# A change to a kernel

A Trainium2 kernel in raw Bass. Each change is traced through the code before it is run; then its result is given, and at the end why.

## The inputs

From the reference program:

~~~python
D_MODEL = 1024
BATCH = 1
SEQ = 1024
DEPTH = 1
CTX_LEN = 256
GRID_W = 64
CHUNK = 64
EPS = 1e-6
GLA_HEADS = 4
GLA_DK = 64
GLA_DV = 128
GLA_INNER = GLA_HEADS * GLA_DV
GLA_RANK = 16
GLA_GATE_NORM = 16.0
SSD_HEADS = 8
SSD_P = 64
SSD_N = 64
SSD_GROUPS = 2
SSD_INNER = SSD_HEADS * SSD_P
SSD_CONV_DIM = SSD_INNER + 2 * SSD_GROUPS * SSD_N
CONV_K = 3
D_MIX = GLA_INNER + SSD_INNER
D_FF = -(-8 * D_MODEL // (3 * 256)) * 256
PROJ_SIZES = (GLA_HEADS * GLA_DK, GLA_HEADS * GLA_DK, GLA_INNER, GLA_INNER, 2 * GLA_RANK,
              SSD_INNER, SSD_CONV_DIM, 2 * SSD_HEADS)
D_IN_PROJ = sum(PROJ_SIZES)
PROJ_SPLITS = tuple(int(s) for s in np.cumsum(PROJ_SIZES)[:-1])
DEPTH_2 = 2
N_META = 16
POOL_WIDTH = D_MODEL // 2
POOL_WINDOWS = (2, 4, 8, 16)
POOL_GROUPS = len(POOL_WINDOWS)
POOL_GROUP_DIM = POOL_WIDTH // POOL_GROUPS
N_HEADS = 8
QK_NOPE_DIM = 64
QK_ROPE_DIM = 32
QK_HEAD_DIM = QK_NOPE_DIM + QK_ROPE_DIM
V_HEAD_DIM = 64
MLA_WIDTH = N_HEADS * V_HEAD_DIM
def setup_inputs(seed=0):
    out = dict(first_inputs(seed))
    for name, value in second_inputs(seed + 1).items():
        if name != "x":
            out[name + "_2"] = value
    return out
def setup_inputs(seed=0):
    import zlib
    import numpy as np
    out = dict(_drawn_inputs(seed))
    spreads = {}
    factors = {'ctx': 2.94,
     'c_ctx': 4.583,
     'conv_b': 5.998,
     'gla_bg_f': 3.611,
     'gla_bg_b': 3.731,
     'meta_tokens_2': 6.7,
     'norm_gain_2': 8.0,
     'pool_scale_2': 8.0,
     'q_a_norm_gain_2': 8.0,
     'kv_a_norm_gain_2': 8.0,
     'w_q_b_2': 3.538,
     'q_norm_gain_2': 8.0,
     'k_norm_gain_2': 8.0}
    for name, (base, spread) in spreads.items():
        noise = np.random.default_rng([zlib.crc32(name.encode()), seed]).standard_normal(out[name].shape)
        drawn = base * np.exp(spread * noise) if base else spread * noise
        out[name] = __import__('jax').numpy.asarray(drawn.astype(out[name].dtype))
    for name, factor in factors.items():
        out[name] = (out[name] * factor).astype(out[name].dtype)
    return out
~~~

## The kernel

This version passes the check below. Parts that the changes do not touch are left out, as marked.

~~~python
import concourse.bass as bass
from concourse import mybir
from contextlib import ExitStack
ALU = mybir.AluOpType
ACT = mybir.ActivationFunctionType
AX = mybir.AxisListType
F32 = mybir.dt.float32
F32R = mybir.dt.float32r
BF16 = mybir.dt.bfloat16
I32 = mybir.dt.int32
NCTX, NLAT, NT = 256, 1024, 1280
NM = 16
# ... lines 13 to 27 left out
UNITS = {
# ... lines 29 to 43 left out
def offsets(name):
    off, out = 0, []
# ... lines 46 to 172 left out
        free = [self.leave[b + i] for i in range(n) if self.leave[b + i] is not None]
# ... lines 174 to 179 left out
        self.S, self.H, self.L, self.land, self.hi, self.lo, self.aps = S, H, L, land, hi, lo, aps
        self.seq, self.half, self.by, self.last, self.count = [], [], {}, {}, 0
# ... lines 182 to 212 left out
def sp_weights(e, W, upto):
    while W.sp_u <= min(upto, len(W.seq) - 1):
# ... lines 215 to 218 left out
        off = offsets(name)[0][i]
# ... lines 220 to 238 left out
def dve_weights(e, W, upto):
    while W.lo_u <= min(upto, len(W.seq) - 1):
# ... lines 241 to 244 left out
        hi, lo = W.halves(u)
# ... lines 246 to 251 left out
def pe_gemm(e, W, bank, psum, key, name, units, rhs, nch, N, done, count, M=128):
    bs = [bank.take((key, ci), count, key, ci) for ci in range(nch)]
    k0 = UNITS[name][units[0]][0]
# ... lines 255 to 260 left out
        for ci, (b, free) in enumerate(bs):
# ... lines 262 to 291 left out
def mixer(K):
    nc, I, W, bank, psum, C, R, P = K.nc, K.I, K.W, K.bank, K.psum, K.C, K.R, K.P
    mod, aff, idb, eps = K.mod, K.aff, K.idb, K.eps
# ... lines 295 to 297 left out
    def sb(st, name, shape, dt=F32, side="left"):
        return st.enter_context(nc.sbuf_tensor(name, shape, dt, side=side))
# ... lines 300 to 371 left out
    SG = sb(gl, "SG", [128, 2, 2, 8, 128])
# ... lines 373 to 459 left out
    def proj_ticks(ch):
        todo = [("norm", ch + 1, s) for s in NORM] if ch < 2 else [("conv", *c) for c in CONV]
        heads = 6 if ch else 5
        n = [0]
        def tick():
            n[0] += 1
            k = 1 if ch < 2 else 0 if n[0] <= heads else 2
            out, todo[:k] = todo[:k], []
            return out
# ... lines 469 to 478 left out
        b, free = bank.take(("root", ch), sproj.act, "root", ch)
# ... lines 480 to 483 left out
    def pe_proj(e):
        T, D, A = sproj.pe, sproj.dve, sproj.act
        pe_root(e, 0)
        for ch, (src, s0, N, base) in enumerate(chunks):
            tick, todo = proj_ticks(ch)
# ... lines 489 to 527 left out
    def act_proj(e):
# ... lines 529 to 565 left out
        for ch, (src, s0, N, base) in enumerate(chunks):
            tick, todo = proj_ticks(ch)
# ... lines 568 to 572 left out
            for key in proj_gemms(ch):
# ... lines 574 to 579 left out
                elif m < 6 and ch:
                    r0 = 1 + s0 // 64
                    dst = xp(m).rearrange("p (r c) -> p r c", c=66)[:, r0:r0 + 8, 1:65]
# ... lines 583 to 616 left out
    def dve_proj(e):
        T, D, A = sproj.pe, sproj.dve, sproj.act
        def step(s):
            if s[0] == "conv":
# ... lines 621 to 636 left out
                for tap in range(part * 3, part * 3 + 3):
                    v = img[:, tap // 3:tap // 3 + 16, tap % 3:tap % 3 + 64]
                    wc = P["convw"][:, m * 9 + tap:m * 9 + tap + 1]
                    if tap == 0:
                        e.wait_ge(*A[("wi", 2, m), 0])
                        e.wait_ge(*A["hi", 2, 7])
# ... lines 643 to 652 left out
            if what == "sum":
                e.wait_ge(*A["sq", ch])
# ... lines 655 to 657 left out
            elif what == "rec":
                e.wait_ge(*A["root", ch])
                e.reciprocal(rsd[:, 0:N], rsd[:, 0:N]).then_inc(*D.up("rec", ch))
            elif what[:3] == "mul":
                h = int(what[3])
                ks = slice(h * 4, h * 4 + 4)
                e.wait_ge(*D["rec", ch])
# ... lines 665 to 668 left out
        for ch, (src, s0, N, base) in enumerate(chunks):
            tick, todo = proj_ticks(ch)
            if ch:
                e.wait_ge(*T["chunk", ch - 1])
            for k in range(8):
                e.wait_ge(*A["hi", ch, k])
# ... lines 675 to 698 left out
        for ch, (src, s0, N, base) in enumerate(chunks):
# ... lines 700 to 723 left out
    def pe_ssd(e):
        T, A, D, G = sssd.pe, sssd.act, sssd.dve, sssd.pool
        e.wait_ge(*sproj.act["end"])
# ... lines 727 to 741 left out
        b, free = bank.take("cums", A, "eto")
# ... lines 743 to 751 left out
        for s, n, r in stages(18, 2):
            if s == 0:
# ... lines 754 to 758 left out
                e.matmul(psum[:, b, :], btk[:, t, :], xw[:, n % 3, :], True, True).then_inc(*T.up("st", n))
        T.mark("states")
        for s, j, r in stages(8, 5):
# ... lines 762 to 779 left out
            elif s == 2:
# ... lines 781 to 786 left out
                e.wait_ge(*D["st", 17])
# ... lines 788 to 808 left out
    def act_ssd(e):
# ... lines 810 to 830 left out
        e.wait_ge(*D["st", 17])
        for s, j, r in stages(8, 5):
# ... lines 833 to 845 left out
            elif s == 2:
                e.wait_ge(*D["z", j])
                e.activation(yb[:, 0, :], ys[:, s3, :], ACT.Square).then_inc(*A.up("sq", j))
# ... lines 849 to 857 left out
    def dve_ssd(e):
# ... lines 859 to 882 left out
        for s, n, r in stages(18, 2):
            i, d, t = STATES[n]
            if s == 0:
                if n >= 3:
                    e.wait_ge(*T["st", n - 3])
# ... lines 888 to 892 left out
            ps, dst = psum[:, bank.of["st", n], :], state_of(d, i)
            if i == 0:
                e.wait_ge(*T["st", n])
                e.tensor_copy(dst[0:64], ps[0:64, 0:256]).then_inc(*D.up())
                e.tensor_copy(dst[64:128], ps[64:128, 256:512]).then_inc(*D.up("st", n))
            else:
                e.wait_ge(*D["st", n - 2])
                e.tensor_tensor(dst.rearrange("p (h x) -> p h x", x=64), cur[d].rearrange("p (h x) -> p h x", x=64),
                                et2[:, t, d, :, None].broadcast_to([128, 4, 64]), ALU.mult).then_inc(*D.up())
                e.wait_ge(*T["st", n])
                e.tensor_tensor(dst[0:64], dst[0:64], ps[0:64, 0:256], ALU.add).then_inc(*D.up())
                e.tensor_tensor(dst[64:128], dst[64:128], ps[64:128, 256:512], ALU.add).then_inc(*D.up("st", n))
# ... lines 905 to 911 left out
        for s, j, r in stages(8, 5):
# ... lines 913 to 934 left out
            elif s == 2:
                b, b2 = bank.of["y", j], bank.of["in", j]
                y0 = ys[:, s3, :]
# ... lines 938 to 947 left out
                e.tensor_tensor(y0, y0, psum[:, b, :], ALU.add).then_inc(*D.up("yi", j))
                e.tensor_tensor(y0, y0, yb[:, 0, :], ALU.add).then_inc(*D.up())
                e.wait_ge(*G["yb1", j])
                e.tensor_tensor(y0, y0, yb[:, 1, :], ALU.add).then_inc(*D.up("y3", j))
                e.wait_ge(*zd[s3][j])
                e.tensor_tensor(y0, y0, zt[:, s3, :], ALU.mult).then_inc(*D.up("z", j))
                e.wait_ge(*A["sq", j])
# ... lines 955 to 966 left out
    def pool_ssd(e):
        T, A, D, G = sssd.pe, sssd.act, sssd.dve, sssd.pool
        e.wait_ge(*T["states"])
        e.wait_ge(*D["st", 17])
# ... lines 971 to 989 left out
    def sp_ssd(e):
# ... lines 991 to 993 left out
        e.wait_ge(*D["st", 17])
# ... lines 995 to 1009 left out
    def level_in(n):
        f, Bs, q4 = LEVEL[n]
        lo, s = q4 * 512, n % 2
        ql, kl = qT[:, f, lo:lo + 512], kT[:, f, 256 + lo:768 + lo]
        return s, lo, f, Bs, q4, ql, kl
    def pe_gla(e):
# ... lines 1016 to 1032 left out
        for s, n, r in stages(18, 3):
# ... lines 1034 to 1042 left out
            elif s == 2:
# ... lines 1044 to 1050 left out
                ins.then_inc(*T.up("st", n))
        T.mark("states")
        for s, n in two_pipes():
            if s == 2:
                sl_, lo, f, Bs, q4, ks, qs = *level_in(n)[:5], *reversed(level_in(n)[5:])
# ... lines 1056 to 1082 left out
        for s, n, r in stages(8, 2):
            if s == 0:
# ... lines 1085 to 1087 left out
                e.wait_ge(*A["sq", n])
                e.matmul(psum[:, b, :], C["ones"], dd[:, n % 2, 0, :], True, True).then_inc(*T.up("hn", n))
        T.mark("end")
    def act_gla(e):
# ... lines 1092 to 1111 left out
        for s, n, r in stages(18, 3):
# ... lines 1113 to 1121 left out
            elif s == 1:
                e.wait_ge(*T["kT", n])
                if n >= 3:
                    e.wait_ge(*T["st", n - 3])
# ... lines 1126 to 1129 left out
        e.wait_ge(*D["st", 17])
# ... lines 1131 to 1136 left out
        for d, dst in ((0, qf_), (1, cq[:, :, :])):
            e.activation(dst, cum[:, d * 2:d * 2 + 2, lat], ACT.Exp).then_inc(*A.up("q", d))
# ... lines 1139 to 1143 left out
        for s, n, r in stages(8, 2):
            if s == 0:
# ... lines 1146 to 1149 left out
                e.activation(x, yg[:, h, c * 512:c * 512 + 512], ACT.Square).then_inc(*A.up("sq", n))
# ... lines 1151 to 1154 left out
    def dve_gla(e):
# ... lines 1156 to 1183 left out
        for s, n, r in stages(18, 3):
# ... lines 1185 to 1192 left out
            elif s == 2:
                e.wait_ge(*T["st", n])
                if i:
                    e.wait_ge(*D["st", n - 2])
                dst = sg0[:, d] if i == 0 else SG[:, d, :, (i - 1) if d == 0 else (8 - i), :]
                for f in range(2):
                    for hf in range(2):
# ... lines 1200 to 1202 left out
                        if i == 0:
                            e.tensor_copy(dst[r_, f, :], pu).then_inc(*D.up())
# ... lines 1205 to 1213 left out
        for s, n in two_pipes():
            sl_, lo, f, Bs, q4, ql, kl = level_in(n)
# ... lines 1216 to 1235 left out
            elif s == 3:
                b = bank.of["lv", n]
                dst = att[:, f, :, q4 * 4:q4 * 4 + 4, :]
# ... lines 1239 to 1243 left out
                else:
                    mk = C[f"m{Bs}"].bitcast(I32)[:, None, None, :].broadcast_to([128, 2, 4, 128])
                    e.copy_predicated(dst, mk, pv).then_inc(*D.up("lv", n))
        for d, dst in ((0, qf_), (1, cq[:, :, :])):
            e.wait_ge(*A["q", d])
            e.tensor_tensor(dst, dst, qT[:, :, :], ALU.mult).then_inc(*D.up("q", d))
        for s, n, r in stages(8, 2):
            if s == 1:
# ... lines 1252 to 1255 left out
                e.scalar_tensor_tensor(y, y, P["glan"], rt[:, 0, :], ALU.mult, ALU.mult).then_inc(*D.up())
                e.wait_ge(*rd[n % 2][n])
                e.tensor_tensor(y, y, rt[:, 1, :], ALU.mult).then_inc(*D.up("hn", n))
        e.tensor_tensor(mod[:, 16:48], mod[:, 16:48], P["bmod"][:, 16:48], ALU.add).then_inc(*D.up())
        e.tensor_tensor(aff[:, 2, :], mod[:, 16:24], P["gpost"], ALU.mult).then_inc(*D.up())
        e.scalar_tensor_tensor(aff[:, 3, :], mod[:, 32:40], 1.0, P["fpre"], ALU.add, ALU.mult).then_inc(*D.up())
        e.tensor_tensor(aff[:, 4, :], mod[:, 40:48], P["fpost"], ALU.mult).then_inc(*D.up())
        D.mark("end")
    def pool_gla(e):
# ... lines 1265 to 1272 left out
        for s, n in two_pipes():
            sl_, lo, f, Bs, q4, ql, kl = level_in(n)
# ... lines 1275 to 1309 left out
        pool_mod(e)
        pool_proj(e)
        pool_ssd(e)
        pool_gla(e)
    def sp(e):
        sp_mod(e)
        sp_weights(e, W, W.last["wm", 16] - 1)
        sp_ssd(e)
        sp_gla(e)
# ... lines 1319 to 1332 stand in the diff
    for c in range(n.nch):
        b, free = bank.take(("root", n.key, c), A, "root", n.key, c)
        for f in free:
            e.wait_ge(*f)
        e.wait_ge(*D["sum", n.key])
        e.matmul(psum[:, b, 0:w], ones, n.sq4[:, 0, c * w:(c + 1) * w], True, True).then_inc(
            *T.up("root", n.key, c))
# ... lines 1340 to 1346 stand in the diff
        d = n.sq4[:, 0:2] if k == 0 else n.sq4[:, 2:4]
        e.activation(d, n.x[:, 2 * k:2 * k + 2], ACT.Square).then_inc(*A.up("sq", n.key, k))
    if what == "root":
        w = n.N // n.nch
        for c in range(n.nch):
            e.wait_ge(*T["root", n.key, c])
            e.activation(n.rs[:, c * w:(c + 1) * w], psum[:, bank.of["root", n.key, c], 0:w], ACT.Sqrt,
                         scale=1.0 / n.dim, bias=eps).then_inc(*A.up("root", n.key, c))
def dve_norm(e, what, n, k):
    T, A, D = n.st.pe, n.st.act, n.st.dve
    if what == "sq" and k:
        e.wait_ge(*A["sq", n.key, k])
        e.tensor_tensor(n.sq4[:, 0:2], n.sq4[:, 0:2], n.sq4[:, 2:4], ALU.add).then_inc(*D.up("pair", n.key, k))
    elif what == "root":
        e.wait_ge(*A["sq", n.key, n.kt // 2 - 1])
        e.tensor_tensor(n.sq4[:, 0], n.sq4[:, 0], n.sq4[:, 1], ALU.add).then_inc(*D.up("sum", n.key))
    elif what == "rec":
        for c in range(n.nch):
            e.wait_ge(*A["root", n.key, c])
        e.reciprocal(n.rs, n.rs).then_inc(*D.up("rec", n.key))
    elif what == "sc":
        for c, s in (*n.ready, *n.late):
            e.wait_ge(*c[s])
        if not n.have:
# ... lines 1371 to 1376 stand in the diff
            key, st, hi, lo, src, ready, free, B)
    def steps(self):
        return [("half", self, k) for k in range(8)]
    def __call__(self, k):
        return self.st.dve["lo", self.key, k]
def act_half(e, h, k):
    A = h.st.act
    for c, s in (*h.ready(k), *h.free):
        e.wait_ge(*c[s])
    if h.B is None:
        e.copy(h.hi[:, k], h.src[:, k]).then_inc(*A.up("hi", h.key, k))
    else:
        e.activation(h.hi[:, k], h.src[:, k], ACT.Identity, bias=h.B[:, k:k + 1]).then_inc(*A.up("hi", h.key, k))
def dve_half(e, h, k):
    A, D = h.st.act, h.st.dve
    for c, s in (*h.ready(k), *h.free):
        e.wait_ge(*c[s])
    e.wait_ge(*A["hi", h.key, k])
    hi = h.hi[:, k].bitcast(F32)
    if h.B is None:
        e.tensor_tensor(h.lo[:, k], h.src[:, k], hi, ALU.subtract).then_inc(*D.up("lo", h.key, k))
    else:
        e.scalar_tensor_tensor(h.lo[:, k], h.src[:, k], h.B[:, k:k + 1], hi, ALU.add, ALU.subtract).then_inc(
            *D.up("lo", h.key, k))
class Beside:
    def __init__(self, run):
        self.todo, self.run = [], run
    def tick(self, n=1):
        for _ in range(n):
            if self.todo:
                self.run(self.todo.pop(0))
    def flush(self):
        self.tick(len(self.todo))
def blocks(K):
    nc, I, W, bank, psum, C, R, P = K.nc, K.I, K.W, K.bank, K.psum, K.C, K.R, K.P
    mod, aff, cosn, eps = K.mod, K.aff, K.cosn, K.eps
# ... lines 1413 to 1415 left out
    U, HT, HC = 4160, 520, 260
    HALF = 4 * NTB - 1
    with ExitStack() as fk:
        ar = fk.enter_context(nc.sbuf_tensor("arena", [128, 9 * U + 1848], F32))
    with ExitStack() as fk:
        arr = [fk.enter_context(nc.sbuf_tensor(f"region{i}", [128, U], F32R)) for i in range(9)]
    def v(i, a, n, off=0, dt=None):
        x = ar[:, i * U + off:i * U + off + a * n] if dt is None else arr[i][:, off:off + a * n]
        return x.rearrange("p (a n) -> p a n", n=n)
    rs2, rsl = ar[:, 9 * U:9 * U + HT], ar[:, 9 * U + HT:9 * U + 3 * HT]
    krt = v(9, NTB, 32, off=3 * HT)
    sout, sffn, slay = K.sout, K.sffn, K.slay
    yd = [K.sig(f"y_in{i}") for i in range(3)]
    xld, xst, wld = K.sig("x_load"), K.sig("x_store"), K.sig("h_load")
    metad, posd = K.sig("meta"), K.sig("positions")
    rl = [K.sig(f"ring_in{i}") for i in range(4)]
    rst = [K.sig(f"ring_out{i}") for i in range(4)]
    wqd, wkd = [K.sig(f"wq_in{i}") for i in range(2)], K.sig("wkv_in")
    xc, nx, gg, sqf = v(1, 8, 512), v(7, 8, 512), v(8, 2, 512), v(8, 4, 512, off=1024)
    yc = (v(3, 8, 512), v(2, 8, 512))
    fh, fl, uh, ul = (v(i, 8, 512, dt=F32R) for i in (4, 0, 5, 6))
    yin = (v(7, 8, 512), v(8, 8, 512))
    w0 = v(3, 8, HT)
    w1 = w0[:, :, 8:HT]
# ... lines 1440 to 1455 stand in the diff
    hf = [Halves(f"f{ch}", sout, fh, fl, nx, lambda k, ch=ch: [(sout.dve, ("sc", ("pre", ch), k))],
                 [(sout.pe, (("wo", 0, 7), 0))] if ch == 0 else [(sffn.pe, (("wu", 0, 21), 0))],
                 B=mod[:, 24:32]) for ch in range(2)]
    DOWN = [[(sffn.dve, (("wd", ch, 2, 7), 0))] for ch in range(2)]
    n_end0 = residual("end", sffn, 0, 4, xc, sqf, [*DOWN[0], (xld, ("r", 0))],
                      [(sout.pe, ("root", ("pre", 1), 0))])
    n_in = [Norm(("in", 0, 0), sffn, w0, HT, P["ng2_0"], w0, v(8, 4, HT, off=1024), rsl[:, 0:HT],
                 [(wld, ("w", 0))], nch=2, free=[(sffn.pe, ("root", ("end", 0), 0))])]
# ... lines 1464 to 1476 stand in the diff
                act_half(e, h, k)
            if q == "dve":
                dve_half(e, h, k)
    def step_of(q, e):
        def run(s):
            what, n, k = s
            if what in ("sq", "root", "rec", "sc"):
                if q == "pe" and what == "root":
# ... lines 1485 to 1494 left out
            elif what == "add" and q == "dve":
                key, ch, dst, norm = n
                D = norm.st.dve
                e.wait_ge(*D["sc", norm.key, k])
                for c, s_ in norm.ready:
                    e.wait_ge(*c[s_])
                if (key, ch) == ("end", 1):
                    e.wait_ge(*sffn.pe["end"])
                e.tensor_tensor(dst[:, k], xc[:, k], yc[ch][:, k], ALU.add).then_inc(*D.up("add", (key, ch), k))
            elif what == "angles":
                if q == "dve":
                    dve_angles(e)
                if q == "act":
                    e.wait_ge(*sout.dve["angles"])
                    e.activation(cosn[:, :, :, :], cosn[:, :, :, :], ACT.Sin).then_inc(*sout.act.up("angles"))
                if q == "pool":
                    pool_positions(e)
            elif what == "poolstep" and q == "pool":
                pool_step(e, *n)
            elif what == "poolend" and q == "dve":
                pool_end(e, *n)
            elif q == "pool" and what in ("load", "xload", "store", "wmeta"):
                pool_moves(e, what, n)
        return run
    def pe_out(e, bs):
# ... lines 1520 to 1556 stand in the diff
        e.dma_start(yin[0][:, 4:8, :], YS[:, 4:8, 0:512]).then_inc(*yd[1].up("in", by=16))
        e.dma_start(yin[1], YS[:, :, 512:1024]).then_inc(*yd[2].up("in", by=16))
# ... lines 1559 to 1565 stand in the diff
        pi_, pf = ar[:, 8 * U + 3200:8 * U + 3200 + NTB].bitcast(I32), ar[:, 8 * U + 3220:8 * U + 3220 + NTB]
        ang, kk = v(8, NTB, 16, off=3240), v(8, NTB, 16, off=3400)
        e.wait_ge(*posd["in"])
        e.tensor_copy(pf, pi_).then_inc(*D.up())
        e.tensor_tensor(pf, pf, P["padd"], ALU.add).then_inc(*D.up())
        e.tensor_tensor(ang, pf[:, :, None].broadcast_to([128, NTB, 16]),
                        R["invf"][:, None, :].broadcast_to([128, NTB, 16]), ALU.mult).then_inc(*D.up())
        mg = 12582912.0
        e.tensor_scalar(kk, ang, 1.0 / (2 * PI), mg, ALU.mult, ALU.add).then_inc(*D.up())
# ... lines 1575 to 1583 left out
    def pool_positions(e):
        e.wait_ge(*sout.pe["root", ("pre", 1), 0])
# ... lines 1586 to 1591 left out
        for part, (k0, nk) in enumerate(PARTS):
# ... lines 1593 to 1606 left out
    def act_ffn(e, bs, ch, mid):
        T, A, D = sffn.pe, sffn.act, sffn.dve
        for part, (k0, nk) in enumerate(PARTS):
            for k in range(nk):
# ... lines 1611 to 1621 left out
                if k == 0 and part:
                    e.wait_ge(*T[("wd", ch, part - 1, 7), 0])
# ... lines 1624 to 1630 left out
            for m in range(8):
                key = ("wd", ch, part, m)
                act_weights(e, W, W.last[key] + 2)
                if part == 0:
                    e.wait_ge(*T[key, 0])
                    e.copy(yc[ch][:, m], psum[:, bank.of[key, 0], :]).then_inc(*A.up(key, 0))
                bs.tick()
    def dve_ffn(e, bs, ch, mid):
        T, A, D = sffn.pe, sffn.act, sffn.dve
        for part, (k0, nk) in enumerate(PARTS):
            for k in range(nk):
# ... lines 1642 to 1652 left out
                bs.tick()
            if part == 2:
                mid()
            for m in range(8):
                key = ("wd", ch, part, m)
                dve_weights(e, W, W.last[key] + 2)
                if part:
                    e.wait_ge(*T[key, 0])
                    if part == 1:
                        e.wait_ge(*A[("wd", ch, 0, m), 0])
                    else:
                        e.wait_ge(*D[("wd", ch, 1, m), 0])
                    e.tensor_tensor(yc[ch][:, m], yc[ch][:, m], psum[:, bank.of[key, 0], :], ALU.add).then_inc(
                        *D.up(key, 0))
                bs.tick()
    def ffn(q, f, e, bs):
        for ch in range(2):
            bs.todo += FFN1 if ch else FFN0
# ... lines 1671 to 1676 stand in the diff
            e.wait_ge(*xst["post", 0])
            e.wait_ge(*sout.dve["sc", ("pre", 0), 7])
            e.dma_start(xc, XT[:, :, 512:1024]).then_inc(*xld.up(*n, by=16))
        elif what == "xload" and n == ("r", 0):
            e.wait_ge(*xst["post", 1])
            e.wait_ge(*sout.dve["sc", ("pre", 1), 7])
            e.dma_start(xc, XR[:, :, NM:NM + 512]).then_inc(*xld.up(*n, by=16))
        elif what == "xload":
            e.wait_ge(*xst["end", 0])
            e.dma_start(xc, XR[:, :, NM + 512:L2]).then_inc(*xld.up(*n, by=16))
        elif what == "store":
            key, ch = n
            e.wait_ge(*(sffn if key == "end" else sout).dve["add", n, 7])
            if n == ("end", 1):
                e.dma_start(XR[:, :, HT + 8:L2], w1).then_inc(*xst.up(*n, by=16))
            else:
                e.dma_start(XR[:, :, NM + ch * 512:NM + ch * 512 + 512], xc).then_inc(*xst.up(*n, by=16))
        elif what == "wmeta":
            e.wait_ge(*sffn.dve["lo", ("in", 0, 0), 7])
            e.wait_ge(*sffn.act["hi", ("in", 0, 0), 7])
            e.dma_start(w0[:, :, 0:8], XR[:, :, HT:HT + 8]).then_inc(*wld.up("w", 1, by=16))
        elif what == "load" and n == ("in", 0, 0):
            e.wait_ge(*xst["end", 0])
            e.wait_ge(*metad["in"])
            e.dma_start(w0, XR[:, :, 0:HT]).then_inc(*wld.up("w", 0, by=16))
        elif what == "load" and n[0] in ("next", "again"):
            layer_load(e, n)
    def lay(l):
# ... lines 1705 to 1711 left out
        m.pa, m.sq = v(o_, 2, L2), ar[:, o_ * U + 2 * L2:o_ * U + 2 * L2 + 1280]
# ... lines 1713 to 1718 left out
        free = NTB * 520
# ... lines 1720 to 1724 left out
        m.tmp, m.rq = ar[:, o7 + 3072:o7 + 3648], v(7, 2, 16, off=3648)
# ... lines 1726 to 1730 left out
        m.wg = [v(cr1, 8, HT), v(0, 8, HT)]
        m.hg, m.lg = v(kr1, 8, HT, dt=F32R), v(cr1, 8, HT, dt=F32R)
        m.yh, m.yl, m.mgd = v(kr0, 8, HT, dt=F32R), v(cr0, 8, HT, dt=F32R), v(7, 8, HT)
        m.gb, m.ring = v(1, 4, HC), v(1, 4, HT, off=2080)
        m.gcs = ar[:, U + 1040:U + 2080].rearrange("p (a c n) -> p a c n", a=2, n=HC)
        return m
    M = [lay(0), lay(1)]
    S0, S1 = slay
    n_in1 = [Norm(("next", 1, 0), S0, M[0].wg[1], HT, P["ng2_1"], M[0].wg[1], M[0].ring, rsl[:, 0:HT], [(wld, ("next", 1, 0))],
                  nch=2, free=[]),
             Norm(("next", 1, 1), S1, M[1].wx, HT, P["ng2_1"], M[1].wx, v(7, 4, HT), rsl[:, HT:2 * HT],
                  [(wld, ("next", 1, 1))], nch=2, free=[(S0.dve, ("lo", ("mg", 0, 1), 7)), (S0.act, ("hi", ("mg", 0, 1), 7))])]
    h_first = [h_in[0], Halves(("next", 1, 0), S0, M[0].hg, M[0].lg, M[0].wg[1],
                               lambda k: [(S0.dve, ("sc", ("next", 1, 0), k))],
                               [(S0.pe, (("gate", 0, 1, 7, 1), 1))])]
    h_second = [Halves(("in", l, 1), slay[l], M[l].h2, M[l].l2, M[l].wx,
# ... lines 1747 to 1759 stand in the diff
    LORA = [[n_lora(l, half) for half in range(2)] for l in range(2)]
    n_again = [[Norm(("again", l, half), slay[l], M[l].wg[half], HT, P[f"ng2_{l}"], M[l].wg[half], None,
                     rsl[:, half * HT:(half + 1) * HT], [(wld, ("again", l, half))], have=True) for half in range(2)]
               for l in range(2)]
    h_again = [[Halves(("again", l, half), slay[l], M[l].hg, M[l].lg, M[l].wg[half],
                       lambda k, l=l, half=half: [(slay[l].dve, ("sc", ("again", l, half), k))],
                       [(slay[l].pe, ("s", HALF))] if half == 0 else [(slay[l].pe, (("gate", l, 0, 7, 1), 1))])
                for half in range(2)] for l in range(2)]
    h_mg = [[Halves(("mg", l, half), slay[l], M[l].yh, M[l].yl, M[l].mgd,
                    lambda k, l=l, half=half: [(slay[l].dve, (("up", l, half, k, 1), 1))],
                    [(slay[l].pe, (("up", l, half, 7, 1), 1))]) for half in range(2)] for l in range(2)]
# ... lines 1771 to 1773 left out
    def layer_load(e, n):
        what, l, half = n
        S, m = slay[l], M[l]
        stored_before(e, l, 8 * half if what == "next" and l == 1 else None)
        if n == ("next", 1, 0):
            e.wait_ge(*S0.act["hi", ("again", 0, 1), 7])
            e.wait_ge(*S0.dve["lo", ("again", 0, 1), 7])
            e.dma_start(M[0].wg[1], XR[:, :, 0:HT]).then_inc(*wld.up(*n, by=16))
        elif n == ("next", 1, 1):
            e.wait_ge(*S0.pe["end"])
            e.dma_start(m.wx, XR[:, :, HT:2 * HT]).then_inc(*wld.up(*n, by=16))
        elif half == 0:
            e.wait_ge(*S.pe["s", HALF])
            e.dma_start(m.wg[0], XR[:, :, 0:HT]).then_inc(*wld.up(*n, by=16))
        else:
            e.wait_ge(*S.pe["att", l])
            e.dma_start(m.wg[1], XR[:, :, HT:2 * HT]).then_inc(*wld.up(*n, by=16))
    def stored_before(e, l, upto):
        if l == 0:
            e.wait_ge(*xst["end", 1])
# ... lines 1794 to 1796 left out
    def before_lay(l):
        if l == 0:
            return [(sffn.pe, "end")]
        return [(S0.pe, "end"), (S0.act, "end"), (S0.dve, "end")]
    def gemm1(l, half):
        return ([(("c", l, half, m), 8 + m) for m in range(8)] + [(("u", l, half, m), m) for m in range(4)] +
                [(("kr", l, half), 0)])
    def rounds(l, half, e, bs, q, do):
        for n, (key, i) in enumerate(gemm1(l, half)):
            do(key, i)
            if n == 7:
                if q == "act":
# ... lines 1809 to 1816 stand in the diff
            half_now(e, q, h_second[l])
        else:
            bs.flush()
    def pe_lay1(e, bs, l):
        T, A, D = slay[l].pe, slay[l].act, slay[l].dve
        bs.todo += LAYER[l]
        m = M[l]
        for half in range(2):
            h = h_first[l] if half == 0 else h_second[l]
            def rhs(ci, k):
                return h.hi[:, k, ci * HC:(ci + 1) * HC], h.lo[:, k, ci * HC:(ci + 1) * HC], h(k)
# ... lines 1828 to 1834 left out
        b, free = bank.take(("krt", l), D, "krt")
# ... lines 1836 to 1842 left out
    def act_lay1(e, bs, l):
# ... lines 1844 to 1848 left out
        for half in range(2):
            def do(key, i):
                act_weights(e, W, min(W.last[key] + 2, W.last["kr", l, 1]))
                for ci in range(2):
                    cs = slice(half * HT + ci * HC, half * HT + (ci + 1) * HC)
                    rows = 32 if key[0] == "kr" else 128
                    dst = {"c": m.cqk, "u": m.upl}[key[0]][:, key[3], cs] if rows == 128 else m.krow[:, cs]
                    if key[0] == "u" and l == 0:
                        e.wait_ge(*sffn.pe["root", ("in", 0, 0), 1])
                    e.wait_ge(*T[key, ci])
                    e.copy(dst, psum[0:rows, bank.of[key, ci], 0:HC]).then_inc(*A.up(key, ci))
# ... lines 1860 to 1863 left out
        for half in range(2):
# ... lines 1865 to 1875 left out
    def pool_step(e, l, g, d, k):
        S, m = slay[l], M[l]
        G = S.pool
        src = m.upl[:, g, :] if k == 0 else m.pa[:, (k - 1) % 2, :]
        dst = m.pa[:, k % 2, :]
        if k == 0:
            e.wait_ge(*S.act[("u", l, 1, 3), 1])
            e.wait_ge(*S.pe["krt"])
            if l == 0:
                e.wait_ge(*sffn.dve["add", ("end", 1), 7])
            if g:
                e.wait_ge(*S.dve["mixed", g - 1])
        e.tensor_copy(dst[:, 0:d], src[:, 0:d]).then_inc(*G.up())
        e.tensor_tensor(dst[:, d:L2], src[:, d:L2], src[:, 0:L2 - d], ALU.add).then_inc(*G.up("run", g, k))
    def pool_end(e, l, g, wnd):
        S, m = slay[l], M[l]
# ... lines 1892 to 1911 left out
    def pe_att(e, bs, l):
        S, m = slay[l], M[l]
        T, A, D, G = S.pe, S.act, S.dve, S.pool
        for s, t, r in stages(NTB, 2):
            n, tk = rows_of(t), slice(t * 128, t * 128 + rows_of(t))
            if s == 0:
                for g in range(2):
# ... lines 1919 to 1921 left out
                    if t == 0:
                        e.wait_ge(*wkd[l])
                        for half in range(2):
                            for k0, kt, gn in ((0, 6, f"qa_{l}"), (6, 2, f"kva_{l}")):
                                e.wait_ge(*D["sc", (gn, half), kt - 1])
# ... lines 1927 to 2019 left out
    def act_att(e, bs, l):
        S, m = slay[l], M[l]
        T, A, D, G = S.pe, S.act, S.dve, S.pool
        e.wait_ge(*T["krt"])
        for half in range(2):
            e.wait_ge(*T["root", (f"kva_{l}", half), 1])
        for s, t, r in stages(NTB, 2):
            n, tk = rows_of(t), slice(t * 128, t * 128 + rows_of(t))
            X = m.qt[0:n, t % 2]
            if s == 0:
# ... lines 2030 to 2043 left out
                e.activation(m.sq[0:n, 0:768].rearrange("p (h x) -> p h x", x=96), X[:, 0:8, :], ACT.Square).then_inc(
# ... lines 2045 to 2061 left out
        for g in range(4):
            for c, (c0, c1) in enumerate(((0, 348), (348, 694), (694, L2))):
                e.wait_ge(*T["pg", g, c])
                e.activation(m.upl[:, g, c0:c1], psum[:, bank.of["pg", l, g, c], 0:c1 - c0], ACT.Copy,
                             scale=P[f"ps_{l}"][:, g:g + 1]).then_inc(*A.up("pg", g, c))
# ... lines 2067 to 2099 left out
    def dve_att(e, bs, l):
        S, m = slay[l], M[l]
# ... lines 2102 to 2108 left out
        e.wait_ge(*T["root", (f"kva_{l}", 1), 1])
# ... lines 2110 to 2125 left out
        for t in range(NTB):
# ... lines 2127 to 2135 left out
            e.tensor_reduce(rq[:, 8:16], m.sq[0:n, 768:1280].rearrange("p (h x) -> p h x", x=64), ALU.add).then_inc(*D.up())
            e.tensor_scalar(rq[:, 8:16], rq[:, 8:16], m.krs[0:n, t:t + 1], None, ALU.add).then_inc(*D.up())
            e.wait_ge(*A["qsq", t])
            e.tensor_reduce(rq[:, 0:8], m.sq[0:n, 0:768].rearrange("p (h x) -> p h x", x=96), ALU.add).then_inc(
# ... lines 2140 to 2192 left out
    def pool_att(e, bs, l):
        S, m = slay[l], M[l]
        T, A, D, G = S.pe, S.act, S.dve, S.pool
        if l == 0:
            e.wait_ge(*sffn.dve["add", ("end", 1), 7])
        else:
            for c in (S0.pe, S0.act, S0.dve):
                e.wait_ge(*c["end"])
# ... lines 2201 to 2205 left out
                *wqd[g].up(l, by=16))
        e.wait_ge(*T["krt"])
        e.memset(m.vv[:, :, :, 64:65], 1.0).then_inc(*G.up("ones", l))
        bs.flush()
        bs.todo += after_qk(l)
        bs.flush()
    ZG = [(0, 4, 0), (1, 16, 4)]
    def beside2(l, half):
        out = []
# ... lines 2215 to 2221 stand in the diff
            return h_again[l][1].steps()
        return h_first[1].steps() if l == 0 else []
    def pe_lay2(e, bs, l, half):
        S, m = slay[l], M[l]
        T, A, D = S.pe, S.act, S.dve
        h = h_again[l][half]
        def cut(x, k, ci):
            return x[:, k, ci * HC:(ci + 1) * HC]
        def rhs(ci, k):
            return cut(m.hg, k, ci), cut(m.lg, k, ci), h(k)
        bs.todo += beside2(l, half)
        for z, u0, o in ZG:
            for k in range(4):
                pe_gemm(e, W, bank, psum, ("z", l, half, z, k), f"w2_{l}", [u0 + k], rhs, 2, HC, T, A)
                bs.tick()
        for k in range(8):
            for z, name in ((0, f"pu_{l}"), (1, f"mu_{l}")):
                pe_gemm(e, W, bank, psum, ("gate", l, half, k, z), f"w2_{l}", [20 + 8 * z + k], rhs, 2, HC, T, A)
                bs.tick()
# ... lines 2241 to 2253 left out
        S, m = slay[l], M[l]
# ... lines 2255 to 2299 left out
        S, m = slay[l], M[l]
# ... lines 2301 to 2356 left out
    def pool_lay2(e, bs, l, half):
        S, m = slay[l], M[l]
# ... lines 2359 to 2361 left out
        def load(k):
            if k < 4:
                e.wait_ge(*D[("up", l, half, 7, 1), 1])
                if half and l == 0:
                    e.wait_ge(*T["root", ("next", 1, 0), 1])
# ... lines 2367 to 2372 left out
            e.dma_start(m.ring[:, k % 4, :], XR[:, k, half * HT:(half + 1) * HT]).then_inc(
# ... lines 2374 to 2377 left out
        for k in range(8):
            e.wait_ge(*D[("wo2", l, half, k), 1])
            r = m.ring[:, k % 4, :]
            if l == 0:
                e.dma_start(XR[:, k, half * HT:(half + 1) * HT], r).then_inc(*rst[k % 4].up(l, half, k, by=16))
            elif half == 0:
                e.dma_start(OUT[k * 128:(k + 1) * 128, 0:HT - NM], r[:, NM:HT]).then_inc(
                    *rst[k % 4].up(l, half, k, by=16))
            else:
                e.dma_start(OUT[k * 128:(k + 1) * 128, HT - NM:NLAT], r).then_inc(*rst[k % 4].up(l, half, k, by=16))
# ... lines 2388 to 2394 left out
        bs = Beside(step_of("pe", e))
# ... lines 2396 to 2406 left out
        bs = Beside(step_of("act", e))
# ... lines 2408 to 2417 left out
        bs = Beside(step_of("dve", e))
# ... lines 2419 to 2428 left out
        bs = Beside(step_of("pool", e))
        begin(e)
        pool_out(e, bs)
        for todo in (FFN0, FFN1):
# ... lines 2433 to 2447 left out
def build(nc, I, OUT, stop=0):
    kind = "Internal"
    K = Common()
    K.nc, K.I, K.OUT = nc, I, OUT
# ... lines 2452 to 2455 left out
    with ExitStack() as root:
        signals = []
        def sig(name):
            signals.append(Count(root.enter_context(nc.semaphore(name))))
            return signals[-1]
        K.sig = sig
        def sb(name, shape, dt=F32):
            return root.enter_context(nc.sbuf_tensor(name, shape, dt))
        K.psum = root.enter_context(nc.psum_tensor("psum", [128, 8, 512], F32))
        K.bank = Banks()
        S = sb("stage", [128, Weights.NS, 1024])
# ... lines 2467 to 2475 left out
        K.P = {n: K.par[:, a:b] for n, (a, b) in PARS.items()}
# ... lines 2477 to 2480 left out
        K.aff = sb("aff", [128, 8, 8])
        K.cosn = sb("cosn", [128, 2, NTB, 16])
        K.late = sig("mod_rows")
        K.smod, K.sproj, K.sssd, K.sgla, K.sout, K.sffn = (
            Stage(K, n) for n in ("mod", "proj", "ssd", "gla", "out", "ffn"))
        K.slay = [Stage(K, "layer0"), Stage(K, "layer1")]
# ... lines 2487 to 2517 left out
def host_arrays(x, c, ctx, c_ctx, w_mod, b_mod, norm_mix_pre, norm_mix_post, norm_ffn_pre, norm_ffn_post,
# ... lines 2519 to 2562 left out
    def col(v, n):
# ... lines 2564 to 2619 left out
~~~

## The check

Each version is built for the chip and then run in the instruction-level simulator with its race detector on. The run must end, and the outputs must be finite and agree with the reference within bounds. A version can fail by a data race, a semaphore race, a deadlock, NaN or inf, wrong values, a read of memory that it has not written, or a refusal by the build. The simulator fills memory that was never written with NaN and refuses most reads of bytes that still belong to an earlier tile.

## Change 1, to the kernel above

~~~diff
--- before.py
+++ after.py
@@ -1319,14 +1319,20 @@
     return pe, act, dve, pool, sp
 class Norm:
     def __init__(self, key, st, x, N, A, dst, sq4, rs, ready, nch=1, have=False, kt=8, dim=1024, free=(),
-                 late=()):
+                 late=(), by_two=None):
+        self.by_two = by_two
         self.key, self.st, self.x, self.N, self.A, self.dst, self.sq4, self.rs = key, st, x, N, A, dst, sq4, rs
         self.ready, self.nch, self.have, self.kt, self.dim, self.free, self.late = ready, nch, have, kt, dim, free, late
-    def steps(self):
+    def squares(self):
+        return [("sq", self, j) for j in range(self.kt // 2)]
+    def scales(self):
+        return [("sc", self, k) for k in range(self.kt)]
+    def steps(self, *gaps):
+        a, b, c = gaps or (0, 0, 0)
         out = [("load", self.key, 0)]
         if not self.have:
-            out += [("sq", self, j) for j in range(self.kt // 2)] + [("root", self, 0), ("rec", self, 0)]
-        return out + [("sc", self, k) for k in range(self.kt)]
+            out += a * GAP + self.squares() + b * GAP + [("root", self, 0)] + c * GAP + [("rec", self, 0)]
+        return out + self.scales()
 def pe_norm(e, n, bank, psum, ones):
     T, A, D = n.st.pe, n.st.act, n.st.dve
     w = n.N // n.nch
@@ -1340,7 +1346,7 @@
 def act_norm(e, what, n, k, bank, psum, eps):
     T, A, D = n.st.pe, n.st.act, n.st.dve
     if what == "sq":
-        for c, s in (*n.ready, *(n.free if k == 0 else ())):
+        for c, s in (*(n.by_two(k) if n.by_two else n.ready), *(n.free if k == 0 else ())):
             e.wait_ge(*c[s])
         if k >= 2:
             e.wait_ge(*D["pair", n.key, k - 1])
@@ -1371,6 +1377,7 @@
             e.wait_ge(*D["rec", n.key])
         e.scalar_tensor_tensor(n.dst[:, k], n.x[:, k], n.A[:, k:k + 1], n.rs, ALU.mult, ALU.mult).then_inc(
             *D.up("sc", n.key, k))
+GAP = [("gap", None, 0)]
 class Halves:
     def __init__(self, key, st, hi, lo, src, ready, free, B=None):
         self.key, self.st, self.hi, self.lo, self.src, self.ready, self.free, self.B = (
@@ -1440,16 +1447,27 @@
     XT = I["xT"].rearrange("(k p) t -> p k t", p=128)
     hy = [Halves("y0", sout, fh, fl, yin[0], lambda k: [(yd[k // 4], "in")], ()),
           Halves("y1", sout, uh, ul, yin[1], lambda k: [(yd[2], "in")], ())]
-    def residual(key, st, ch, col, dst, sq4, ready, free):
-        n = Norm((key, ch), st, yc[ch], 512, aff[:, col, :], yc[ch], sq4, rs2[:, 0:512], ready, free=free)
+    def residual(key, st, ch, col, dst, sq4, ready, free, by_two=None):
+        n = Norm((key, ch), st, yc[ch], 512, aff[:, col, :], yc[ch], sq4, rs2[:, 0:512], ready, free=free, by_two=by_two)
         return n, n.steps() + [("add", (key, ch, dst, n), k) for k in range(8)] + [("store", (key, ch), 0)]
+    def added(n, key, ch, dst, nxt):
+        out = []
+        for j in range(4):
+            for k in (2 * j, 2 * j + 1):
+                out += [("sc", n, k), ("add", (key, ch, dst, n), k)]
+            out.append(nxt.squares()[j])
+        return out + [("store", (key, ch), 0)]
+    def pair_of(st, key):
+        return lambda k: [(st.dve, ("add", key, 2 * k + 1))]
     def last_of(st, key):
         return [(st.dve, ("add", key, 7))]
     Y = [[(sout.act, (("wo", ch, 7), 0))] for ch in range(2)]
     n_post = [residual("post", sout, ch, 2, xc, sqf, [*Y[ch], (xld, ("x", ch))],
-                       [] if ch == 0 else [(sout.pe, ("root", ("pre", 0), 0))]) for ch in range(2)]
+                       [] if ch == 0 else [(sout.pe, ("root", ("pre", 0), 0))],
+                       (lambda k: [(sout.act, (("wo", 0, 2 * k + 1), 0))]) if ch == 0 else None) for ch in range(2)]
     n_pre = [Norm(("pre", ch), sout, xc, 512, aff[:, 3, :], nx, sqf, rs2[:, 0:512],
                   last_of(sout, ("post", ch)), free=[(sout.pe, ("root", ("post", ch), 0))],
+                  by_two=pair_of(sout, ("post", ch)),
                   late=[(sout.act, ("hi", "y0", 7)), (sout.act, ("sq", ("pre", ch), 3))] + (
                       [(sout.act, ("hi", "f0", 7)), (sout.dve, ("lo", "f0", 7))] if ch else []))
              for ch in range(2)]
@@ -1464,13 +1482,23 @@
     h_in = [Halves(("in", 0, 0), sffn, v(4, 8, HT, dt=F32R), v(0, 8, HT, dt=F32R), w0,
                    lambda k: [(sffn.dve, ("sc", ("in", 0, 0), k))], [(sffn.pe, (("wu", 1, 21), 0))])]
     n_end1 = residual("end", sffn, 1, 4, w1, v(7, 4, 512), [*DOWN[1], (xld, ("r", 1))],
-                      [(sout.dve, ("lo", "f1", 7)), (sout.act, ("hi", "f1", 7))])
+                      [(sout.dve, ("lo", "f1", 7)), (sout.act, ("hi", "f1", 7))],
+                      lambda k: [(sffn.dve, (("wd", 1, 2, 2 * k + 1), 0))])
     n_in.append(Norm(("in", 0, 1), sffn, w0, HT, P["ng2_0"], w0, v(7, 4, HT), rsl[:, HT:2 * HT],
                      [(wld, ("w", 1)), *last_of(sffn, ("end", 1))], nch=2,
-                     free=[(sffn.pe, ("root", ("end", 1), 0))], late=[(xst, ("end", 1))]))
+                     free=[(sffn.pe, ("root", ("end", 1), 0))], late=[(xst, ("end", 1))],
+                     by_two=lambda k: [(wld, ("w", 1)), *pair_of(sffn, ("end", 1))(k)]))
     FFN0 = [("xload", ("x", 1), 0)] + n_post[1][1] + n_pre[1].steps() + [("angles", 0, 0)]
     FFN1 = [("xload", ("r", 0), 0)] + n_end0[1] + n_in[0].steps() + [("xload", ("r", 1), 0)]
-    LAY0 = [("wmeta", 0, 0)] + n_end1[1] + n_in[1].steps()
+    LAY0 = [("wmeta", 0, 0), ("root", n_end1[0], 0)] + 2 * GAP + [("rec", n_end1[0], 0)]
+    LAY0 += added(n_end1[0], "end", 1, w1, n_in[1]) + 4 * GAP + [("root", n_in[1], 0), ("rec", n_in[1], 0)]
+    LAY0 += n_in[1].scales()
+    END1 = [x for s in n_end1[0].squares() for x in (*GAP, s)]
+    OUT1 = [[("root", n_post[0][0], 0), ("rec", n_post[0][0], 0)]]
+    OUT1[0] += added(n_post[0][0], "post", 0, xc, n_pre[0])[0:2]
+    OUT1 += [added(n_post[0][0], "post", 0, xc, n_pre[0])[a:b] for a, b in ((2, 7), (7, 14), (14, 21))]
+    OUT1 += [[], [("root", n_pre[0], 0), ("rec", n_pre[0], 0)], n_pre[0].scales(), []]
+    OUT0 = [[hy[1].steps()[m]] + ([n_post[0][0].squares()[m // 2]] if m % 2 else []) for m in range(8)]
     def half_now(e, q, h):
         for k in range(8):
             if q == "act":
@@ -1520,37 +1548,29 @@
         def rhs_of(h):
             return lambda ci, k: (h.hi[:, k], h.lo[:, k], h(k))
         for ch in range(2):
-            if ch:
-                bs.todo += n_post[0][1] + n_pre[0].steps()
             for m in range(8):
                 pe_gemm(e, W, bank, psum, ("wo", ch, m), "wo", [m], rhs_of(hy[ch]), 1, 512, sout.pe, sout.act)
-                bs.tick(6 if ch else 1)
-            bs.flush()
+                bs.todo += OUT1[m] if ch else OUT0[m]
+                bs.flush()
     def act_out(e, bs):
         T, A, D = sout.pe, sout.act, sout.dve
         half_now(e, "act", hy[0])
-        bs.todo += hy[1].steps()
         for ch in range(2):
-            if ch:
-                bs.todo += n_post[0][1] + n_pre[0].steps()
             for m in range(8):
                 key = ("wo", ch, m)
                 act_weights(e, W, W.last[key] + 2)
                 e.wait_ge(*T[key, 0])
                 e.copy(yc[ch][:, m], psum[:, bank.of[key, 0], :]).then_inc(*A.up(key, 0))
-                bs.tick(6 if ch else 1)
-            bs.flush()
+                bs.todo += OUT1[m] if ch else OUT0[m]
+                bs.flush()
         half_now(e, "act", hf[0])
     def dve_out(e, bs):
         half_now(e, "dve", hy[0])
-        bs.todo += hy[1].steps()
         for ch in range(2):
-            if ch:
-                bs.todo += n_post[0][1] + n_pre[0].steps()
             for m in range(8):
                 dve_weights(e, W, W.last["wo", ch, m] + 2)
-                bs.tick(6 if ch else 1)
-            bs.flush()
+                bs.todo += OUT1[m] if ch else OUT0[m]
+                bs.flush()
         half_now(e, "dve", hf[0])
     def pool_out(e, bs):
         e.dma_start(yin[0][:, 0:4, :], YS[:, 0:4, 0:512]).then_inc(*yd[0].up("in", by=16))
@@ -1559,7 +1579,7 @@
         e.dma_start(xc, XT[:, :, 0:512]).then_inc(*xld.up("x", 0, by=16))
         e.dma_start(XR[:, :, 0:NM], I["metaT"].rearrange("(k p) t -> p k t", p=128)).then_inc(
             *metad.up("in", by=16))
-        bs.todo += n_post[0][1] + n_pre[0].steps()
+        bs.todo += [("store", ("post", 0), 0)]
         bs.flush()
     def dve_angles(e):
         D = sout.dve
@@ -1671,6 +1691,7 @@
             def mid():
                 bs.flush()
                 half_now(e, q, h_in[0] if ch else hf[1])
+                bs.todo += END1 if ch else []
             f(e, bs, ch, mid)
     def pool_moves(e, what, n):
         if what == "xload" and n == ("x", 1):
@@ -1747,13 +1768,14 @@
                        (lambda k: [(sffn.dve, ("sc", ("in", 0, 1), k))]) if l == 0 else
                        (lambda k: [(S1.dve, ("sc", ("next", 1, 1), k))]),
                        [(slay[l].pe, (("kr", l, 0), 1))]) for l in range(2)]
-    LAYER = [LAY0, n_in1[1].steps()]
+    LAYER = [LAY0, n_in1[1].steps(7, 4, 0)]
     def n_lora(l, half):
         hs = slice(half * HT, (half + 1) * HT)
         out = []
         for k0, kt, dim, g in ((0, 6, 768, f"qa_{l}"), (6, 2, 256, f"kva_{l}")):
             x = M[l].cqk[:, k0:k0 + kt, hs]
-            out.append(Norm((g, half), slay[l], x, HT, P[g], x, v(7, 4, HT), rs2,
+            sq4, rs = (v(7, 2, HT, off=4 * HT), v(7, 1, HT, off=6 * HT)[:, 0]) if k0 else (v(7, 4, HT), rs2)
+            out.append(Norm((g, half), slay[l], x, HT, P[g], x, sq4, rs,
                             [(slay[l].act, (("c", l, half, k0 + kt - 1), 1))], nch=2, kt=kt, dim=dim,
                             free=[(slay[l].act, ("tail", l, half))]))
         return out
@@ -1809,8 +1831,9 @@
                     slay[l].act.mark("tail", l, half)
             bs.tick(4)
             if n == 7:
-                for x in LORA[l][half]:
-                    bs.todo += x.steps()
+                q_, kv_ = LORA[l][half]
+                bs.todo += q_.squares() + kv_.squares() + 2 * GAP + [("root", q_, 0), ("root", kv_, 0)]
+                bs.todo += [("rec", q_, 0), ("rec", kv_, 0)] + q_.scales() + kv_.scales()
         if half == 0:
             while any(s[0] == "sc" and s[1].key in (("in", 0, 1), ("next", 1, 1)) for s in bs.todo):
                 bs.tick()
@@ -2215,7 +2238,7 @@
         if half == 0:
             out += n_again[l][1].steps()
         elif l == 0:
-            out += n_in1[0].steps()
+            out += n_in1[0].steps(0, 1, 0)
         return out
     def beside3(l, half):
         if half == 0:
~~~

### Trace

1. The diff, in order.
- `Norm` gains `by_two`, `squares`, `scales` and gaps in `steps`.
- `act_norm` "sq" waits on `by_two(k)` in place of `ready`.
- `GAP` is a no-op step.
- `residual` takes `by_two`; `added` interleaves sc, add and the next norm's squares; `pair_of` names adds.
- `n_post[0]`, `n_pre`, `n_end1[0]` and `n_in[1]` get per-pair waits.
- LAY0 is rebuilt, and END1, OUT1 and OUT0 are new.
- `pe_out`, `act_out` and `dve_out` run OUT0/OUT1 per m; `pool_out` keeps only the store.
- `mid` queues END1 for ch 1.
- LAYER[1] gets gaps 7, 4, 0.
- The `kva` norm gets its own sq4 and rs in region 7. Lora steps are reordered, and `n_in1[0]` gets one gap.

2. Are the new names and keys real? `pair_of(sout, ("post", ch))` yields ("add", ("post", ch), 2k+1). The add step marks `D.up("add", (key, ch), k)`, which matches. GAP is a module name read only at call time. A step ("gap", None, 0) matches no printed branch of `run`, and the `while any(s[0] == "sc" and s[1].key ...)` test stops before `.key`. These close.

3. LAY0 length. The new one has 1+1+2+1+21+4+2+8 = 40 items; the old one had 1+24+15 = 40. With `bs.tick(4)`, 32 are done by n=7 and the rest by n=9. Lora steps follow in the same list, so engines keep one relative order.

4. END1: does it fit? It has 8 items and there are 8 ticks in the part-2 m loop. Square 0 runs at m=1 and waits for D ("wd",1,2,1), which DVE issues at its own m=1 before its tick. Square 2 waits for pair 1, done by DVE at m=3. Its sq4 is `v(7,4,512)` and the free waits cover lo and hi f1, the last readers of `nx`. No cycle appears.

5. `n_in[1]` squares start before all end1 adds finish. Square k reads rows 2k and 2k+1 of w0. The wait on add 2k+1 covers both rows by the cumulative DVE count, and (wld, ("w",1)) covers columns 0 to 7. sq4 shares region 7 with end1's, freed by PE root ("end",1). rs differs: rsl against rs2. Closed.

6. `kva` buffers. sq4 is at 4*520 = 2080 to 3120 and rs at 3120 to 3640; `m.rq` starts at 3648. kt=2 gives one square into sq4[:,0:2], and "root" adds rows 0 and 1. rs overlaps `m.tmp` (from o7+3072, with o7 in a line left out). `pe_att` waits for the last sc of both norms and halves before the first q matmul. Who writes tmp lies in left-out lines; the printed lines show no fault. For half 1, ACT root writes rs only after PE root, which follows D sum, which DVE issues after half 0's scales.

7. Layer 1 gaps give 1+7+4+4+1+1+8 = 26 items, within 32 ticks. `n_in1[0].steps(0,1,0)` gives 16. Nothing new waits in either.

8. Now OUT0. Its item m is `hy[1].steps()[m]`, plus for odd m `n_post[0][0].squares()[m // 2]`. Before the change, the squares of post 0 ran during ch=1. Where do they write? `n_post` passes `sqf`, and `sqf = v(8, 4, 512, off=1024)` is region 8, elements 1024 to 3072. The source of `hy[1]` is `yin[1] = v(8, 8, 512)`, elements 0 to 4096 of the same region. So sqf rows 0 to 3 are yin[1] rows 2 to 5. Neither line is changed.

9. First trips on ACT.
- m=0: hi y1 row 0.
- m=1: hi row 1, then square 0 into sqf[0:2], which is yin[1] rows 2 and 3. Its waits are `("wo",0,1)` on ACT; free is [].
- m=2: `e.copy(h.hi[:, 2], h.src[:, 2])` reads row 2, which now holds squares of yc[0].
- m=3: hi row 3 likewise, then square 1 over rows 4 and 5.
The DMA that filled yin[1] was awaited through yd[2] at m=0, so nothing reloads it. Rows 2 to 5 of the second chunk's input are destroyed on every schedule.

10. Is it only a value fault, or also unordered? DVE reads the same rows in `dve_half`: lo row m = src − hi. Rows 2 and 3: ACT's write precedes hi 2, and DVE waits for hi 2, so these are ordered. DVE's pair 1 writes rows 2 and 3 after waiting for A sq 1, which follows hi 2 and hi 3; ordered. Square 1 at m=3 precedes hi 4, so DVE's lo 4 sees it in order.

11. Middle trip, m=5. ACT issues hi 5, then square 2, k=2, into `n.sq4[:, 2:4]`, rows 4 and 5 again. Its waits are ("wo",0,5) on ACT and D pair 1. DVE issued pair 1 in its m=3 tick. DVE reads row 4 for lo 4 in its m=4 tick and row 5 for lo 5 in its m=5 tick, both later than pair 1. Does another wait order them? ACT's copy waits for T ("wo",0,5). That matmul needs the low half of weight unit 5, which DVE makes at m=3 through `dve_weights(..., W.last + 2)`, before lo 4. ACT's weights at m=5 reach unit 7; even a single stage slot would require only DVE's low half of unit 6, issued at the head of m=4, before lo 4. T of chunk 0 uses hy[0], not hy[1]. So nothing orders ACT's write of rows 4 and 5 after DVE's reads of them.

12. Last trip, m=7: square 3 waits for pair 2, which DVE issues at m=5 after lo 4 and lo 5; ordered. The old placement was closed because ACT's copy of ("wo",1,m) waited for a matmul over all of hy[1], so both halves had been read. That is why free was empty, and the move to chunk 0 drops that cover.

13. OUT1 briefly: the root goes after wo(1,0), then sc and add pairs. `added` gives 21 items, cut 0:2, 2:7, 7:14, 14:21, complete. xc is covered by `ready` in sc and add. n_pre's squares reuse sqf after PE root ("post",0). Its late waits on hi y0 and sq 3 precede the scales into nx. No cycle: all three engines run the same lists after the same m.

14. Weighing. Two faults share one cause, the overlap of sqf with yin[1]. The overwritten inputs would give wrong finite values in the final comparison. The unordered pair, ACT square 2 against DVE lo 4 and lo 5, arises during the run with the race detector on, and comes before any output comparison. The forecast is a data race in SBUF region 8, with wrong values as the fallback.

Verdict before the run: it fails with a data race (chance of passing: 4 in 100).

### Result

The version failed with a data race.

~~~text
RaceCondition: Single-core race (core 0)
WRITE(arena) without proper synchronization with prior op READ(arena) which is DVE instruction #849, but this WRITE is only synchronized with DVE instructions through #847.
Prior Instruction I-29298 : DVE TensorTensor wait:S[w_lo]>=65 out=[dt.float32r@region6_set+2048:[[4160, 128], [1, 512]]] in=[dt.float32@arena_set+35328:[[39288, 128], [1, 512]], dt.float32@region5_set+2048:[[4160, 128], [1, 512]]] op=AluOpType.subtract  update:S[out_dve]++1
Current Instruction I-22330 : ACT Activation wait:S[out_act]>=22 out=[dt.float32@arena_set+35328:[[39288, 128], [1, 1024]]] in=[dt.float32@arena_set+14528:[[39288, 128], [1, 1024]], 0, 1, 0] func=ActivationFunctionType.Square  update:S[out_act]++1
~~~

## Trying a fix

Step 11 found it: element 35328 is 8*4160+2048, `yin[1]` row 4; ACT's square 2 writes there, and DVE #849 is the `lo` of that row. Post 0 needs squares outside region 8: region 7 is free after `y0`, which also mends step 9's overwriting.

~~~diff
--- before.py
+++ after.py
@@ -1463,6 +1463,7 @@
         return [(st.dve, ("add", key, 7))]
     Y = [[(sout.act, (("wo", ch, 7), 0))] for ch in range(2)]
-    n_post = [residual("post", sout, ch, 2, xc, sqf, [*Y[ch], (xld, ("x", ch))],
-                       [] if ch == 0 else [(sout.pe, ("root", ("pre", 0), 0))],
+    n_post = [residual("post", sout, ch, 2, xc, sqf if ch else v(7, 4, 512), [*Y[ch], (xld, ("x", ch))],
+                       [(sout.dve, ("lo", "y0", 7)), (sout.act, ("hi", "y0", 7))] if ch == 0 else
+                       [(sout.pe, ("root", ("pre", 0), 0))],
                        (lambda k: [(sout.act, (("wo", 0, 2 * k + 1), 0))]) if ch == 0 else None) for ch in range(2)]
     n_pre = [Norm(("pre", ch), sout, xc, 512, aff[:, 3, :], nx, sqf, rs2[:, 0:512],
~~~

Both halves of `y0` are made before OUT0, so the new waits close no cycle and region 7 has no reader left. `n_pre[0]` first writes `sqf` after DVE's add 1, which follows every `y1` read, and writes `nx` only after the post root has read its squares. No space or count changes. The main risk is a hidden second fault, likely where the `kva` `rs` overlaps `m.tmp` or in the rebuilt LAY0. Chance of passing: 77 in 100.

The patched version passed the check.

The run confirms the predicted pass under the simulator; the patched version was not run on a chip. The patch cures the fault and gives up no part of the change: the post 0 squares stay in chunk 0. The forecast's risks, of which the `m.tmp` one rested on left-out lines, did not show. The `free` entries were not tested apart from the new buffer, so their need is not proven.

## Why change 1 failed

The deciding rule is in the message: a write needs synchronization with a prior read of the same bytes. A second rule is plain program order: scratch may not take bytes that a later step has still to read.

Before the change the squares of post 0 ran in chunk 1, after a matmul over all of `hy[1]`; that position was the protection, and `free` could stay `[]`.

A chip would be harmed (not run): by code order ACT itself writes squares over rows 2 and 3 before `hi` reads them, and the Trainium skill's PSUM page calls the ScalarE queue strict FIFO.

The trace in hindsight. The forecast was right, by the real cause. Steps 8 and 11 decided it: the overlap of `sqf` with `yin[1]`, then square 2 against lo 4, the exact pair in the message.

Recounted and holding: LAY0 has 40 items old and new, `added` has 21, LAYER[1] has 26, and the region 7 offsets are 2080, 3120 and 3640.

Step 11's statements on which weight low halves cover m=5 rest partly on left-out lines. The message bears out their conclusion, though it does not name the weight units.

Step 6 left the writer of `m.tmp` open, and step 2 spoke only of printed branches. The pass of the patched version, which keeps those lines, raises no objection under the simulator.

The overwriting of `yin[1]` rows in step 9 is absent from the patched version. Wrong values themselves were not seen, since the race ended the failing run.

To carry over. When a step is moved earlier in an interleaved schedule, compute the offsets of its scratch buffer against every view of the same region that is still to be read or written, and recheck its `free` list, even an empty one, since the old position may have been part or all of its protection.
